# A change to a kernel

A Trainium2 kernel in raw Bass. Each change is traced through the code before it is run; then its result is given, and at the end why.

## The inputs

From the reference program:

~~~python
D_MODEL = 1024
BATCH = 1
SEQ = 512
DEPTH = 1
CHUNK = 64
N_MEM = 256
HEAD_DIM = 64
D_MIX = D_MODEL
FOX_HEADS = D_MIX // 2 // HEAD_DIM
CHK_HEADS = D_MIX // 2 // HEAD_DIM
D_FOX = FOX_HEADS * HEAD_DIM
D_CHK = CHK_HEADS * HEAD_DIM
LEFT_CHUNKS = 8
BAND = (LEFT_CHUNKS + 1) * CHUNK
MAX_REL = 128
N_REL = 2 * MAX_REL + 1
Q_BLOCK = 128
MEM_HEADS = 4
MEM_HEAD_DIM = D_MODEL // MEM_HEADS
D_FF = 4 * D_MODEL
EPS = 1e-6
D_IN = 3 * D_FOX + FOX_HEADS + 3 * D_CHK
DEPTH_2 = 2
N_MIXERS = 2
CONV_WIDTH = 31
HGRN_HEADS = 8
HGRN_DK = D_MODEL // HGRN_HEADS
HGRN_DV = D_MODEL // HGRN_HEADS
FORGET_DIM = HGRN_HEADS * HGRN_DK
D_FF_2 = 4 * D_MODEL
N_CONV_LAYERS = (DEPTH_2 + 1) // 2
N_HGRN_LAYERS = DEPTH_2 // 2
_drawn_inputs = setup_inputs
def setup_inputs(seed=0):
    out = dict(first_inputs(seed))
    for name, value in second_inputs(seed + 1).items():
        if name != "x":
            out[name + "_2"] = value
    return out
def setup_inputs(seed=0):
    import zlib
    import numpy as np
    out = dict(_drawn_inputs(seed))
    spreads = {}
    factors = {'norm1_g_2': 6.932,
     'norm2_g_2': 3.176,
     'ada_b_2': 4.649,
     'conv_dw_b_2': 25.792,
     'conv_ln_g_2': 8.0,
     'conv_ln_b_2': 45.76,
     'hgrn_lb_logits_2': 8.0,
     'hgrn_gn_g_2': 8.0}
    for name, (base, spread) in spreads.items():
        noise = np.random.default_rng([zlib.crc32(name.encode()), seed]).standard_normal(out[name].shape)
        drawn = base * np.exp(spread * noise) if base else spread * noise
        out[name] = __import__('jax').numpy.asarray(drawn.astype(out[name].dtype))
    for name, factor in factors.items():
        out[name] = (out[name] * factor).astype(out[name].dtype)
    return out
~~~

## The kernel

This version passes the check below. Parts that the changes do not touch are left out, as marked.

~~~python
import itertools
from contextlib import ExitStack
import numpy as np
import concourse.bass as bass
from concourse import mybir
F = mybir.dt.float32
FR = mybir.dt.float32r
U32 = mybir.dt.uint32
ALU = mybir.AluOpType
ACT = mybir.ActivationFunctionType
AX = mybir.AxisListType
ADD, MUL, SUB, MAX, MIN = ALU.add, ALU.mult, ALU.subtract, ALU.max, ALU.min
T = 512
KB = 8
EPS = 1e-6
NEG = -1.0e30
NRAW, NSPLIT, NTMP = 2, 3, 5
TAPS = 31
QUADS = 4
# ... lines 20 to 25 stand in the diff
for _name, _w in [("mix_pre", 8), ("bf", 1), ("eps", 1), ("mix_out", 8), ("mix_post", 8), ("mem_kv", 8), ("mem_pre", 8), ("mem_post", 8),
                  ("ff_pre", 8), ("ff_post", 8), ("n1", 16), ("n2", 16), ("ada_b", 96), ("dw", 8 * TAPS),
                  ("dw_b", 8), ("ln_g", 8), ("ln_b", 8), ("lbl", 16), ("gn", 8), ("final", 8), ("c", 8)]:
# ... lines 29 to 32 left out
ROOT, SILU, SIGMOID = "natural_log_exp_and_others", "silu_and_others", "sigmoid_and_others"
# ... lines 34 to 36 left out
    def up(self, *key, by=1):
        self.value += by
        self.of[key] = self.value
        return self.sem, by
    def at(self, *key):
        return self.sem, self.of[key] if self.counted else 0
# ... lines 43 to 45 left out
    def wait_ge(self, sem, value):
        if self.e is not None and self.met.get(id(sem), 0) < value:
            self.met[id(sem)] = value
            self.e.wait_ge(sem, value)
# ... lines 50 to 52 left out
    def wait_ge(self, sem, value):
        return self
class Slots:
    def __init__(self, n):
        self.free = [(i, ()) for i in range(n)]
    def get(self):
        return self.free.pop(0)
    def put(self, i, *events):
        self.free.append((i, events))
def run(gen):
    for _ in gen:
        pass
def weave(main, side, ratio, start=0.0):
    acc = start
    for _ in main:
# ... lines 68 to 72 left out
    for _ in side:
# ... lines 74 to 89 left out
def stagger(gens, gap):
    gens, live, more, n = iter(gens), [], True, 0
    while more or live:
        if more and n % gap == 0:
            g = next(gens, None)
            if g is None:
                more = False
# ... lines 97 to 103 left out
def alongside(rounds, work, rates):
    due, left = 0.0, True
    for i, _ in enumerate(rounds):
        due += rates[min(i, len(rates) - 1)]
        while left and due > 0.5:
            size = next(work, None)
            left = size is not None
            due -= size or 0.0
    for _ in work:
        pass
def direct(blk):
# ... lines 115 to 120 stand in the diff
        self.made, self.owed, self.due = 0, [], []
        self.lin, self.obk, self.tmps = Slots(6), Slots(2), Slots(NTMP)
        self.acc, self.nsq, self.tail, self.direct, self.rstd_free = (), 0, None, None, ()
        self.ncol, self.nbusy, self.hidden = 0, 0, None
        self.to_add, self.beside = None, None
        self.build()
# ... lines 127 to 136 stand in the diff
            self.lows()
        return n
# ... lines 139 to 145 stand in the diff
    def paced(self, work):
        for size in work:
# ... lines 148 to 154 left out
    def last_low(self):
# ... lines 156 to 166 stand in the diff
                for j, b in late:
                    self.lin.put(b, *ev(tag, j, b))
                late.clear()
                self.last_low()
        c = 0
# ... lines 172 to 178 stand in the diff
            for m0 in range(0, span, 128 * group):
                parts = []
                for m in range(m0, m0 + 128 * group, 128):
# ... lines 182 to 194 stand in the diff
                if before is not None and len(late) + len(parts) >= hold:
                    before()
                    before = None
                late += [(p["j"], p["b"]) for p in parts]
                if not lag:
                    flush()
                yield width / T
            c += span
        flush()
    def fresh_tm(self, tag, name, k0, c0, src, ev):
        n = self.take(name, k0, c0, 256)
        parts = []
# ... lines 207 to 209 left out
        self.do("lin_tm", n=n, src=src, parts=parts, ks=range(KB))
        self.piece_done[n] = parts[-1]["key"]
        for p in parts:
# ... lines 213 to 248 stand in the diff
            self.direct = None
        else:
            b, after = self.lin.get()
            total, tail, key = self.acc, self.tail, ("mm", "sum", tag)
            self.tail = None
# ... lines 254 to 260 stand in the diff
            b, after = self.lin.get()
            self.do("busy", tag=tag, n=busy, b=b, after=after)
            self.lin.put(b, ("mm", "busy", tag))
            self.acc = (("mm", "busy", tag),)
# ... lines 265 to 267 left out
        s, free = self.tmps.get()
        b, after = self.direct_bank
# ... lines 270 to 282 left out
        w, blk, id_ = 128 * (i + 1), 4 * g + p, (g, p, i)
# ... lines 284 to 288 left out
        wait = []
# ... lines 290 to 304 left out
        wait = []
# ... lines 306 to 308 left out
        for u, free in zip(us, wait):
# ... lines 310 to 352 left out
    def post_pre(self, tag, nxt, src):
# ... lines 354 to 386 left out
        self.rstd_free = (("dve", "post", tag, KB - 1),)
    def x_event(self, tag, j):
# ... lines 389 to 398 stand in the diff
            held = s
        self.do("mod_lo", tag=tag, j=KB - 1, s=held)
        self.tmps.put(held, ("lo", tag, KB - 1))
        self.rstd_free = (("dve", "mod", tag, KB - 1),)
    def ffn(self, tag, w1, r1, w2, r2, src, scaled, ev2):
        def to_hidden(q):
            def ev(t, j, b):
                s, free = self.tmps.get()
                self.do("hidden", tag=tag, lin=t, q=q, j=j, b=b, s=s, after=free, scaled=scaled)
                self.last_low()
                self.hidden = dict(tag=tag, q=q, j=j, s=s)
                if scaled:
                    self.rstd_free = (("dve", "relu", tag, q, j),)
                self.tmps.put(s, ("lo", tag, q, j))
                return (("dve" if scaled else "act", "relu", tag, q, j),)
            return ev
        for q in range(4):
            yield from self.linear((tag, 1, q), w1, r1, 1024 * q, 1024, src, to_hidden(q),
                                   before=(lambda: self.close(tag, 1024)) if scaled and q == 0 else None,
                                   fresh=4 if q == 0 else 0, hold=5)
# ... lines 419 to 430 stand in the diff
        do = self.do
        self.lslots, self.pslots = Slots(6), Slots(4)
        self.ob, self.chead = {}, {}
        self.made = 1
        src = ("h", "mix")
        def first_squares(j):
            for x in (j, j + 1):
                if x < 5:
# ... lines 439 to 445 stand in the diff
                        do("tail", j=x, s=self.tail[0], t=s)
                        self.tmps.put(s, ("dve", "tail", x))
# ... lines 448 to 464 left out
            def ev(t, j, b):
                do("ev_q", lin=t, j=j, b=b, blk=base + j)
                return (("dve", "q", base + j),)
            return ev
        def to_k(base):
            def ev(t, j, b):
                do("ev_k", lin=t, j=j, b=b, blk=base + j)
                self.rstd_free = (("dve", "k", base + j),)
                return (("dve", "k", base + j),)
            return ev
        def to_v(g):
            def ev(t, i, c, b, key):
                do("ev_v", lin=key, g=g, i=i, c=c, b=b)
                return (("act", "v", g, i, c),)
# ... lines 479 to 533 left out
        self.rstd_free = (("dve", "ynorm", KB - 1),)
        def to_block(tag):
            def ev(t, j, b):
                if j == KB - 1:
                    self.square(tag, j, ("bank", b), (("mm", "lin", t, j),), last=True)
                do("ev_block", tag=tag, lin=t, j=j, b=b)
                if j < KB - 1:
                    self.square(tag, j, ("ymix", j), (("act", "y", tag, j),))
                return (("act", "y", tag, j),)
# ... lines 543 to 578 left out
        run(stagger((munit(h, i) for h in range(4) for i in range(4)), 1))
# ... lines 580 to 582 left out
            def ev(t, j, b):
                do("ev_y", q=q, lin=t, j=j, b=b)
                who = "act" if q == 0 else "dve"
                if q == 3:
                    self.square("ff_post", j, ("yff", j), ((who, "y", q, j),), last=j == KB - 1)
                return ((who, "y", q, j),)
# ... lines 589 to 614 left out
        src = ("h", "c1")
# ... lines 616 to 621 left out
            def ev(t, j, b):
                s, free = self.tmps.get()
                do("ev_u", lin=t, b=b, s=s, a=abank[blk], blk=blk, after=free)
                self.tmps.put(s, ("dve", "u", blk))
                return (("act", "sig", blk),)
# ... lines 627 to 670 left out
        for blk in range(KB):
# ... lines 672 to 711 left out
        last = taps_pe(KB - 1)
# ... lines 713 to 717 left out
        db, free = self.lin.get()
# ... lines 719 to 726 left out
        b, after = self.lin.get()
# ... lines 728 to 731 left out
        self.acc = (("mm", "mean"),)
# ... lines 733 to 740 left out
        self.rstd_free = (("dve", "lng", KB - 1),)
# ... lines 742 to 746 left out
        src = ("h", "r1")
# ... lines 748 to 764 left out
                def ev(t, j, b):
                    do("sig_z", lin=t, h=h, d=d, b=b, after=xfree[x])
                    self.after(2, lambda: do("ev_z", h=h, d=d, qs=st["qs"]))
                    if d == 1:
                        def then():
                            (s, free), (keys, kfree) = self.tmps.get(), self.tmps.get()
                            do("keysum", h=h, s=s, after=free)
                            do("gather", h=h, g=1, s=keys, after=kfree)
                            head[h] = (s, st["qs"], keys)
                        self.after(2, then)
                    return (("act", "hf", h, d),)
# ... lines 776 to 781 left out
        ends, gslot, normed = {}, {}, set()
# ... lines 783 to 786 left out
        def sums(h):
            b, free = self.lin.get()
            do("hsum", h=h, b=b, after=free)
            ends[h]["b"] = b
        def end(past):
            h = past["h"]
            do("hnorm", **past)
            self.obk.put(past["o"], ("dve", "ho", h))
            normed.add(h)
            gate_out(h)
        def scan(h):
# ... lines 798 to 805 left out
            for lev in range(8):
# ... lines 807 to 811 left out
                if lev < 5:
                    keys, free = self.tmps.get()
# ... lines 814 to 822 left out
                if past and lev == 1:
                    sums(h - 1)
# ... lines 825 to 831 stand in the diff
                b, free = self.lin.get()
# ... lines 833 to 842 left out
        def to_g(h):
            def ev(t, j, b):
                s, free = self.tmps.get()
                do("sig_g", lin=t, h=h, b=b, s=s, after=free)
                def then():
# ... lines 848 to 856 stand in the diff
            if h + 1 < KB:
                yield from project(h + 1)
            if h in values_at:
                yield from self.linear_tm(("hv", values_at[h]), "hgrn_in", 0, 3072 + 256 * values_at[h], 256, src, to_hv,
                                          keep=True)
            for g in gates_at.get(h, ()):
                yield from self.linear(("hg", g), "hgrn_in", 0, 4096 + 128 * g, 128, src, to_g(g), nc_=128, lag=True,
                                       keep=True)
# ... lines 865 to 868 left out
        for _ in range(12 + lead):
            next(first)
        for h in range(KB - 1):
            size = 12 + (8 if h in values_at else 4 * len(gates_at[h])) - (lead if h == 0 else 0)
            alongside(scan(h), self.paced(beside_scan(h)) if h else first, [size / sum(pace) * p for p in pace])
        last = scan(KB - 1)
        alongside((next(last) for _ in range(7)), self.paced(beside_scan(KB - 1)), [16 / 7.3 * p for p in pace])
        def split(j):
# ... lines 877 to 902 stand in the diff
        def sem(name):
            return ctx.enter_context(nc.semaphore(name))
# ... lines 905 to 919 left out
        s_mm = Flag(sem("s_psum_ready"))
        s_whi, s_wlo, s_wlo_pool = (Flag(sem(f"s_weight_{n}")) for n in ("high", "low", "low_by_pool"))
        s_hi, s_lo = Flag(sem("s_block_high")), Flag(sem("s_block_low"))
        s_act, s_dve, s_pool = Flag(sem("s_act_tile")), Flag(sem("s_dve_tile")), Flag(sem("s_pool_tile"))
        flags = {"mm": s_mm, "act": s_act, "dve": s_dve, "pool": s_pool, "hi": s_hi, "lo": s_lo}
        LANDED = 16
        xT = sb(ctx, "xT", [128, KB, T])
        hH = sb(ctx, "hH", [128, KB, T], FR)
        hL = sb(ctx, "hL", [128, KB, T], FR)
        raw = sb(ctx, "raw", [128, NRAW, 2048])
        wH = sb(ctx, "wH", [128, NSPLIT, 2048], FR)
        wL = sb(ctx, "wL", [128, NSPLIT, 2048], FR)
        tmp = sb(ctx, "tmp", [128, NTMP, T])
        rstd = sb(ctx, "rstd", [128, T])
        nacc = sb(ctx, "nacc", [128, T])
# ... lines 935 to 937 left out
        mod = sb(ctx, "mod", [128, 96])
        modA = sb(ctx, "modA", [128, 32])
        ident, ones = cst[:, 0:128], cst[:, 128:256]
        banks = [ctx.enter_context(nc.psum_tensor(f"bank{i}", [128, T], F)) for i in range(8)]
        def vc(name, j):
            return vec[:, VEC[name] + j:VEC[name] + j + 1]
# ... lines 944 to 952 left out
        with ExitStack() as st:
            st.enter_context(nc.sbuf_tensor("keep", [128, 26, T], F))
# ... lines 955 to 974 left out
            ho = sb(st, "ho", [128, KB, T])
# ... lines 976 to 989 left out
        def block(name, j):
            if name in ("ymix", "bank"):
                return ymix[j] if name == "ymix" else banks[j][:]
            return {"xT": xT, "qk": qk, "yff": yff}[name][:, j, :]
# ... lines 994 to 996 left out
        def low(n):
            return s_wlo_pool if by_pool(n) else s_wlo
# ... lines 999 to 1015 left out
        def modcol(lay, seg, j):
            return mod[:, 48 * lay + 8 * seg + j:48 * lay + 8 * seg + j + 1]
        def modgain(lay, i, j):
            return modA[:, 16 * lay + 8 * i + j:16 * lay + 8 * i + j + 1]
# ... lines 1020 to 1026 left out
        def event(ev):
            if ev[0] == "x":
                return s_x[ev[1]], LANDED
            if ev[0] == "rows":
                return s_rows, LANDED
            return flags[ev[0]].at(*ev[1:])
# ... lines 1033 to 1036 left out
        def levels(h, lev):
# ... lines 1038 to 1042 left out
            low = view(hT, T0, [[512, 2], [2 * g, n]])
# ... lines 1044 to 1047 left out
        def tensor_program(pe):
            mm = pe.e.matmul
            for it in plan.items:
# ... lines 1051 to 1054 left out
                                                          "level8", "hout", "hsum", "square_mm") else ():
                    pe.wait_ge(*event(ev))
# ... lines 1057 to 1066 stand in the diff
                                for ev in p["after"]:
                                    pe.wait_ge(*event(ev))
# ... lines 1069 to 1074 stand in the diff
                            i = mm(out, wL[:, s, m:m + 128], xh[:, k, 0:width], start=False, stop=k == KB - 1)
                            if k == KB - 1:
                                i.then_inc(*s_mm.up(*p["key"]))
# ... lines 1078 to 1108 left out
                elif kind == "close" and it["total"] is not None:
                    pe.wait_ge(s_cst, LANDED)
# ... lines 1111 to 1121 stand in the diff
                    m.then_inc(*s_mm.up("busy", it["tag"]))
                elif kind == "square_mm":
                    pe.wait_ge(*s_act.at("sqm", it["tag"], it["j"]))
                    mm(banks[it["b"]][:], ones, tmp[:, it["s"], :], start=it["j"] == 0, stop=it["j"] == KB - 1).then_inc(
# ... lines 1126 to 1275 left out
        def scalar_program(act):
            do = act.e.activation
            held = [None]
            def tables(name):
                if held[0] != name:
                    held[0] = name
                    act.e.preload_act_table_set(name)
# ... lines 1283 to 1287 left out
            for it in plan.items:
# ... lines 1289 to 1304 left out
                elif kind == "split0":
                    j = it["j"]
                    act.wait_ge(s_x[j // 2], LANDED)
# ... lines 1308 to 1317 stand in the diff
                    act.wait_ge(s_vec0, LANDED)
                    do(out, banks[it["b"]][:, 0:4], ACT.Ln, bias=vc("eps", 0), scale=1.0 / 1024).then_inc(
                        *s_act.up("rows", it["tag"]))
# ... lines 1321 to 1327 stand in the diff
                        act.wait_ge(*s_pool.at("bias", (0, 7, 3)))
# ... lines 1329 to 1341 stand in the diff
                    act.wait_ge(*event(plan.x_event(it["tag"], it["j"])))
                    do(tmp[:, it["s"], :], xT[:, it["j"], :], ACT.Square).then_inc(*s_act.up("sqm", it["tag"], it["j"]))
# ... lines 1344 to 1359 left out
                elif kind == "soft_exp":
                    for u in it["us"]:
                        c = u["c"]
                        nm, rs = small[:, c + 1:c + 2], small[:, c + 2:c + 3]
                        L = Lb[:, u["l"], 0:u["w"]]
# ... lines 1365 to 1458 left out
                elif kind == "ada_sum":
# ... lines 1460 to 1465 left out
                    for q in range(4):
                        act.e.dma_start(mod[:, 16 * ch + 4 * q:16 * ch + 4 * q + 4],
                                        view(arow, 0, [[4, 128], [1, 4]], p0=32 * q, parts=1)).then_inc(s_mod, LANDED)
# ... lines 1469 to 1476 stand in the diff
                    tables(SIGMOID)
# ... lines 1478 to 1625 left out
                elif kind == "sig_g":
                    for ev in it["after"]:
                        act.wait_ge(*event(ev))
                    tables(SIGMOID)
                    act.wait_ge(*s_mm.at("lin", it["lin"], 0))
# ... lines 1631 to 1642 stand in the diff
                kind = it["kind"]
                if kind == "weight_lo":
                    n = it["n"]
                    if n >= len(plan.pieces) or by_pool(n):
# ... lines 1647 to 1655 stand in the diff
                    dve.wait_ge(s_first[q // 2], LANDED)
                    dve.wait_ge(*s_whi.at(0, q))
                    e.tensor_tensor(wL[:, 0, c], raw[:, 0, c], wH[:, 0, c].bitcast(F), SUB).then_inc(*s_wlo.up(0, q))
# ... lines 1659 to 1676 left out
                    e.scalar_tensor_tensor(out=qk[:, it["blk"], :], in0=banks[it["b"]][:], scalar=0.125, in1=rstd[:],
                                           op0=MUL, op1=MUL).then_inc(*s_dve.up("q", it["blk"]))
# ... lines 1679 to 1683 left out
                    e.tensor_tensor(qk[:, 8 + it["blk"], :], banks[it["b"]][:], rstd[:], MUL).then_inc(
                        *s_dve.up("k", it["blk"]))
# ... lines 1686 to 1696 left out
                    e.scalar_tensor_tensor(out=g, in0=z, scalar=0.0, in1=g, op0=MAX, op1=ADD).then_inc(*s_dve.up("gate", 5))
                    dve.wait_ge(*s_dve.at("gate", 5))
                    e.tensor_tensor_scan(z, g, g, 0.0, ADD, ALU.bypass).then_inc(*s_dve.up("gate", 6))
# ... lines 1700 to 1741 left out
                    e.tensor_copy(qk[:, it["blk"], :], banks[6 + it["o"]][:]).then_inc(*s_dve.up("y", it["blk"]))
# ... lines 1743 to 1850 left out
                elif kind == "ada_mod":
# ... lines 1852 to 1856 left out
                    for lay, i, nm, seg in ((0, 0, "n1", 1), (0, 1, "n2", 4), (1, 0, "n1", 1), (1, 1, "n2", 4)):
                        m0, o = 48 * lay + 8 * seg, 16 * lay + 8 * i
                        if m0 // 16 == ch:
                            dve.wait_ge(*s_dve.at("mod", ch))
                            e.scalar_tensor_tensor(out=modA[:, o:o + 8], in0=mod[:, m0:m0 + 8], scalar=1.0,
                                                   in1=vec[:, VEC[nm] + 8 * lay:VEC[nm] + 8 * lay + 8],
                                                   op0=ADD, op1=MUL).then_inc(*s_dve.up("modA", lay, i))
                elif kind == "mod":
                    tag, j = it["tag"], it["j"]
# ... lines 1866 to 1875 stand in the diff
                    dve.wait_ge(*s_hi.at(tag, j))
                    e.scalar_tensor_tensor(out=hL[:, j, :], in0=tmp[:, it["s"], :], scalar=modcol(lay, 3 * i, j),
                                           in1=hH[:, j, :].bitcast(F), op0=ADD, op1=SUB).then_inc(*s_lo.up(tag, j))
                elif kind == "resid":
                    j = it["j"]
# ... lines 1881 to 1888 stand in the diff
                    dve.wait_ge(*s_mm.at("lin", ("a", blk), 0))
                    dve.wait_ge(*event(plan.x_event("ff_post", KB - 1)))
                    dve.wait_ge(*event(plan.x_event("ff_post", KB - 2)))
# ... lines 1892 to 1905 left out
                        e.scalar_tensor_tensor(out=yc[:, blk, :] if it["last"] else y, in0=uc[:, blk, k:k + T], scalar=w,
                                               in1=y, op0=MUL, op1=ADD).then_inc(*s_dve.up("tap", blk, k))
# ... lines 1908 to 2005 left out
                    e.tensor_tensor(low, low, up, MUL).then_inc(*s_dve.up("low", h, lev))
# ... lines 2007 to 2024 left out
                elif kind == "gate_out":
                    h = it["h"]
                    dve.wait_ge(*s_dve.at("hg", h))
                    dve.wait_ge(*s_dve.at("ho", h))
                    e.tensor_tensor(ho[:, h, :], ho[:, h, :], tmp[:, it["s"], :], MUL).then_inc(*s_dve.up("hog", h))
                elif kind == "ho_split":
# ... lines 2031 to 2041 stand in the diff
            for it in plan.items:
                kind = it["kind"]
                if kind == "weight_lo":
                    n = it["n"]
                    if n >= len(plan.pieces) or not by_pool(n):
# ... lines 2047 to 2056 stand in the diff
                        pool.wait_ge(*event(ev))
                    e.tensor_tensor(nacc[:], nacc[:], tmp[:, it["s"], :], ADD).then_inc(*s_pool.up("acc", it["tag"], it["j"]))
# ... lines 2059 to 2078 left out
                elif kind == "post_x" and it["pool"]:
# ... lines 2080 to 2083 left out
                        pool.wait_ge(s_x[j // 2], LANDED)
# ... lines 2085 to 2090 stand in the diff
                    e.memset(uc[:, :, 0:15], 0.0).then_inc(*s_pool.up("pad", 0))
                    e.memset(uc[:, :, T + 15:T + 31], 0.0).then_inc(*s_pool.up("pad"))
# ... lines 2093 to 2121 left out
        def sync_program(sp):
# ... lines 2123 to 2138 left out
            for it in plan.items:
# ... lines 2140 to 2181 left out
                elif kind == "masks":
                    sp.wait_ge(*event(plan.x_event("m1x", KB - 1)))
# ... lines 2184 to 2190 stand in the diff
        for program in programs:
# ... lines 2192 to 2196 left out
        def _(eng):
            sync_program(Lane(eng))
        @block_.gpsimd
        def _(eng):
            pool_program(Lane(eng))
        @block_.vector
        def _(eng):
            vector_program(Lane(eng))
        @block_.scalar
        def _(eng):
# ... lines 2207 to 2220 left out
        k0 = conv_first(b)
# ... lines 2222 to 2225 left out
    parts = [_columns(x["g_mix_pre"][0]), bf, np.full((128, 1), EPS, f32), _columns(x["g_fox_out"][0]), _columns(x["g_chk_out"][0]),
             _columns(x["g_mix_post"][0]), _columns(x["g_mem_kv"][0]), _columns(x["g_mem_pre"][0]),
             _columns(x["g_mem_post"][0]), _columns(x["g_ff_pre"][0]), _columns(x["g_ff_post"][0]),
             _columns(x["norm1_g_2"].reshape(-1)), _columns(x["norm2_g_2"].reshape(-1)),
             _columns(x["ada_b_2"].reshape(-1)), dw, _columns(x["conv_dw_b_2"][0]), _columns(x["conv_ln_g_2"][0]),
             _columns(x["conv_ln_b_2"][0]), _columns(x["hgrn_lb_logits_2"].reshape(-1)),
# ... lines 2232 to 2266 left out
~~~

## The check

Each version is built for the chip and then run in the instruction-level simulator with its race detector on. The run must end, and the outputs must be finite and agree with the reference within bounds. A version can fail by a data race, a semaphore race, a deadlock, NaN or inf, wrong values, a read of memory that it has not written, or a refusal by the build. The simulator fills memory that was never written with NaN and refuses most reads of bytes that still belong to an earlier tile.

## Change 1, to the kernel above

~~~diff
--- before.py
+++ after.py
@@ -20,6 +20,7 @@
 BY_POOL = (0, 2, 4, 5)
 BUSY = 4
 EARLY = 6
+OUT_POOL = 2
 RW, RM = 1.4, 0.52
 VEC = {}
 _n = 0
@@ -115,6 +116,8 @@
     return blk in (0, KB - 1)
 def conv_first(blk):
     return 15
+def cols(fine):
+    return ((slice(0, T // 2), (0,)), (slice(T // 2, T), ())) if fine else ((slice(0, T), ()),)
 class Schedule:
     def __init__(self):
         self.items, self.pieces, self.piece_done = [], [], {}
@@ -127,10 +130,10 @@
     def do(self, kind, **kw):
         kw["kind"] = kind
         self.items.append(kw)
-    def take(self, name, k0, c0, nc_, ahead=True):
+    def take(self, name, k0, c0, nc_, ahead=True, keep=False):
         n = len(self.pieces)
         self.pieces.append((name, k0, c0, nc_))
-        self.lows()
+        self.lows(1 if keep else 99)
         if ahead:
             self.highs(n + NSPLIT)
         if n == 0:
@@ -139,7 +142,7 @@
     def highs(self, n):
         while self.made < n:
             self.do("weight_hi", n=self.made)
-            self.owed.append(self.made)
+            self.owed += [(self.made, 0), (self.made, 1)]
             self.made += 1
     def after(self, steps, then):
         self.due.append([steps, then])
@@ -156,11 +159,11 @@
         if self.hidden is not None:
             self.do("hidden_lo", **self.hidden)
             self.hidden = None
-    def lows(self):
-        for n in self.owed:
-            self.do("weight_lo", n=n)
-        self.owed.clear()
-    def linear(self, tag, name, k0, c0, ncols, src, ev, width=T, nc_=256, before=None, lag=False, fresh=0, hold=1, keep=False, ahead=True):
+    def lows(self, most=99):
+        for n, x in self.owed[:most]:
+            self.do("weight_lo", n=n, x=x)
+        del self.owed[:most]
+    def linear(self, tag, name, k0, c0, ncols, src, ev, width=T, nc_=256, before=None, lag=False, fresh=0, hold=1, keep=False, step=2, ahead=True):
         late = []
         def flush():
             if before is None:
@@ -172,7 +175,7 @@
         while c < ncols:
             group = fresh if c == 0 and fresh else 1
             span = max(nc_, 128 * group)
-            ns = [self.take(name, k0, c0 + c + x, nc_, ahead=ahead and x == 0) for x in range(0, span, nc_)]
+            ns = [self.take(name, k0, c0 + c + x, nc_, ahead=ahead and x == 0, keep=keep) for x in range(0, span, nc_)]
             if self.beside is not None:
                 self.beside()
                 self.beside = None
@@ -182,13 +185,13 @@
                     b, after = self.lin.get()
                     parts.append(dict(n=ns[m // nc_], m=m % nc_, b=b, after=after, key=("lin", tag, (c + m) // 128),
                                       j=(c + m) // 128))
-                for k in range(0, KB, 2):
-                    self.do("lin", nc=nc_, src=src, width=width, parts=parts, ks=(k, k + 1))
-                    if k < 6:
+                for k in range(0, KB, step):
+                    self.do("lin", nc=nc_, src=src, width=width, parts=parts, ks=range(k, k + step))
+                    if k + step < KB:
                         yield width / T
                         flush()
-                    if k == 2 and not keep:
-                        self.lows()
+                    if k == 2:
+                        self.lows(1 if keep else 99)
                 for x, n in enumerate(ns):
                     if m0 < nc_ * (x + 1) <= m0 + 128 * group:
                         self.piece_done[n] = parts[-1]["key"]
@@ -213,36 +216,36 @@
             self.lin.put(p["b"], *ev(tag, p["i"], 0, p["b"], p["key"]))
     def linear_tm(self, tag, name, k0, c0, ncols, src, ev, width=T, keep=False):
         for c in range(0, ncols, 256):
-            n = self.take(name, k0, c0 + c, 256)
+            n = self.take(name, k0, c0 + c, 256, keep=keep)
             for i in range(width // 128):
                 b, after = self.lin.get()
                 parts = [dict(i=i, b=b, after=after, key=("lin", tag, c, i))]
                 self.do("lin_tm", n=n, src=src, parts=parts, ks=range(4))
                 yield 1.0
-                if i == 1 and not keep:
-                    self.lows()
+                if i == 1:
+                    self.lows(1 if keep else 99)
                 self.do("lin_tm", n=n, src=src, parts=parts, ks=range(4, KB))
                 if i == width // 128 - 1:
                     self.piece_done[n] = parts[0]["key"]
                 self.lin.put(b, *ev(tag, i, c, b, parts[0]["key"]))
                 yield 1.0
-    def square(self, tag, j, blk, after, last=False, by="pool"):
+    def square(self, tag, j, blk, after, last=False, by="pool", fine=False):
         if last:
             s, free = self.tmps.get()
             self.tail = (s, ("act", "sq", tag, j))
-            self.do("square", tag=tag, j=j, blk=blk, s=s, after=(*after, *free), add=None)
+            self.do("square", tag=tag, j=j, blk=blk, s=s, after=after, free=free, add=None, fine=fine)
             return
         if self.nsq == 0:
-            self.do("square", tag=tag, j=j, blk=blk, s=None, after=(*after, *self.acc), add=None)
+            self.do("square", tag=tag, j=j, blk=blk, s=None, after=after, free=self.acc, add=None, fine=False)
             self.acc = (("act", "sq", tag, j),)
         else:
             s, free = self.tmps.get()
-            self.do("square", tag=tag, j=j, blk=blk, s=s, after=(*after, *free), add=self.acc, by=by)
+            self.do("square", tag=tag, j=j, blk=blk, s=s, after=after, free=free, add=self.acc, by=by, fine=False)
             self.to_add = dict(tag=tag, j=j, s=s, add=self.acc)
             self.tmps.put(s, (by, "acc", tag, j))
             self.acc = ((by, "acc", tag, j),)
         self.nsq += 1
-    def close(self, tag, size, busy=0, out=None):
+    def close(self, tag, size, busy=0, out=None, fine=False):
         if self.direct is not None:
             b, after, total, tail = self.direct[0], (), None, None
             key = self.direct[1]
@@ -254,7 +257,7 @@
             if tail is not None:
                 self.tmps.put(tail[0], key)
         self.do("close", tag=tag, size=size, b=b, after=after, total=total, tail=tail, key=key, rstd_free=self.rstd_free,
-                out=out)
+                out=out, fine=fine)
         self.lin.put(b, ("act", "ln", tag))
         self.acc, self.nsq = (key,), 0
         if busy:
@@ -389,10 +392,11 @@
         pool = tag == "ff_post" and j in BY_POOL
         return ("pool" if pool else "dve", "x", tag, j)
     def mod_norm(self, tag, before):
-        self.close(tag, 1024, busy=BUSY)
+        fine = before != "ff_post"
+        self.close(tag, 1024, busy=BUSY, fine=fine)
         for j in range(KB):
             s, free = self.tmps.get()
-            self.do("mod", tag=tag, j=j, s=s, after=(*free, self.x_event(before, j)))
+            self.do("mod", tag=tag, j=j, s=s, fine=fine and j == 0, after=(*free, self.x_event(before, j)))
             if j:
                 self.do("mod_lo", tag=tag, j=j - 1, s=held)
                 self.tmps.put(held, ("lo", tag, j - 1))
@@ -419,12 +423,12 @@
             yield from self.linear((tag, 2, q), w2, r2 + 1024 * q, 0, 1024, ("hid", tag, q), ev2(q))
     def to_x(self, tag, gate, before, last, part=0):
         def ev(t, j, b):
-            self.do("resid", tag=tag, part=part, lin=t, gate=gate, j=j, b=b,
+            self.do("resid", tag=tag, part=part, lin=t, gate=gate, j=j, b=b, fine=last and j == KB - 1,
                     after=(self.x_event(before, j) if part == 0 else ("dve", "x", (tag, part - 1), j),))
             key = ("dve", "x", tag if last else (tag, part), j)
             self.items[-1]["key"] = key
             if last:
-                self.square(tag, j, ("xT", j), (key,), last=j == KB - 1)
+                self.square(tag, j, ("xT", j), (key,), last=j == KB - 1, fine=j == KB - 1)
             return (key,)
         return ev
     def build(self):
@@ -439,7 +443,7 @@
                     self.square("mix", x, ("xT", x), (("x", x // 2),))
                 else:
                     s, free = self.tmps.get()
-                    do("square", tag="mix", j=x, blk=("xT", x), s=s, after=(("x", x // 2), *free), add=None)
+                    do("square", tag="mix", j=x, blk=("xT", x), s=s, after=(("x", x // 2),), free=free, add=None, fine=False)
                     if x == 5:
                         self.tail = (s, ("dve", "tail", 7))
                     else:
@@ -825,7 +829,7 @@
                 if past and lev == 4:
                     do("hroot", **past)
                     self.lin.put(past["b"], ("act", "hln", h - 1))
-                if past and lev == 6:
+                if past and lev == 6 and h < KB - 1:
                     end(past)
                 yield
             for up in range(2):
@@ -848,9 +852,13 @@
                     do("ev_g", h=h, b=b, s=s)
                     gslot[h] = s
                     gate_out(h)
-                self.after(2, then)
+                if h == KB - 1:
+                    final.append(then)
+                else:
+                    self.after(2, then)
                 return (("dve", "hg", h),)
             return ev
+        final = []
         values_at = {0: 1, 2: 2, 4: 3}
         gates_at = {1: (0,), 3: (1,), 5: (2,), 6: (3,), 7: (4, 5, 6, 7)}
         def beside_scan(h):
@@ -877,26 +885,45 @@
             do("ho_split", j=j, after=(("mm", *self.piece_done[last_h]),))
         last_h = len(self.pieces) - 1
         self.lows()
-        for j in range(KB - 1):
+        out = self.linear("hgrn_out", "hgrn_out", 0, 0, 1024, ("h", "ho"), self.to_x("r1x", (1, 2), "m1x", True), fresh=4,
+                          step=1)
+        for j in range(3):
             split(j)
-        out = self.linear("hgrn_out", "hgrn_out", 0, 0, 1024, ("h", "ho"), self.to_x("r1x", (1, 2), "m1x", True), fresh=4)
-        for _ in range(2):
-            next(last)
-            next(out)
+        next(last)
+        for j in range(3, KB - 2):
+            split(j)
+        final[0]()
+        end(ends[KB - 2])
+        split(KB - 2)
+        next(out)
+        next(out)
+        next(last)
+        next(out)
+        next(out)
+        next(last)
+        next(out)
         run(last)
+        sums(KB - 1)
         next(out)
-        sums(KB - 1)
         do("hroot", **ends[KB - 1])
         self.lin.put(ends[KB - 1]["b"], ("act", "hln", KB - 1))
         end(ends[KB - 1])
         split(KB - 1)
         run(out)
         self.mod_norm("m2", "r1x")
-        run(self.ffn("mlp2", "mlp1", 1024, "mlp2", 4096, ("h", "m2"), False,
-                     lambda q: self.to_x("m2x", (1, 5), "r1x", q == 3, q)))
-        self.close("final", 1024)
-        for j in range(KB):
-            do("out", j=j)
+        def to_last(q):
+            add = self.to_x("m2x", (1, 5), "r1x", q == 3, q)
+            def ev(t, j, b):
+                keys = add(t, j, b)
+                if q == 3 and 2 < j < 3 + OUT_POOL:
+                    do("out_gain", j=j - 3)
+                return keys
+            return ev
+        run(self.ffn("mlp2", "mlp1", 1024, "mlp2", 4096, ("h", "m2"), False, to_last))
+        b, free = self.lin.get()
+        self.close("final", 1024, out=(b, free), fine=True)
+        for j in (2, 3, 0, 4, 5, 1, 6, 7):
+            do("out", j=j, rb=b)
 def build_program(nc, a):
     plan = Schedule()
     with ExitStack() as ctx:
@@ -1057,10 +1084,6 @@
                 if kind == "lin":
                     nc_, width, src = it["nc"], it["width"], it["src"]
                     xh, xl = operand(src)
-                    for p in it["parts"]:
-                        x = it["ks"][0] // 2 if p["n"] == 0 else 1
-                        pe.wait_ge(*s_whi.at(p["n"], x))
-                        pe.wait_ge(*low(p["n"]).at(p["n"], x))
                     for k in it["ks"]:
                         if k == 0:
                             for p in it["parts"]:
@@ -1069,6 +1092,9 @@
                         pe.wait_ge(*s_hi.at(*src[1:], k))
                         pe.wait_ge(*s_lo.at(*src[1:], k))
                         for p in it["parts"]:
+                            x = k // 2 if p["n"] == 0 else 1
+                            pe.wait_ge(*s_whi.at(p["n"], x))
+                            pe.wait_ge(*low(p["n"]).at(p["n"], x))
                             out, s, m = banks[p["b"]][:, 0:width], p["n"] % NSPLIT, nc_ * k + p["m"]
                             mm(out, wH[:, s, m:m + 128], xh[:, k, 0:width], start=k == 0, stop=False)
                             mm(out, wH[:, s, m:m + 128], xl[:, k, 0:width], start=False, stop=False)
@@ -1111,11 +1137,12 @@
                     for ev in it["total"]:
                         pe.wait_ge(*event(ev))
                     out, tail = banks[it["b"]][:], it["tail"]
-                    m = mm(out, ones, nacc[:], start=True, stop=tail is None)
-                    if tail is not None:
-                        pe.wait_ge(*event(tail[1]))
-                        m = mm(out, ones, tmp[:, tail[0], :], start=False, stop=True)
-                    m.then_inc(*s_mm.up("sum", it["tag"]))
+                    for c, end in cols(it["fine"]):
+                        m = mm(out[:, c], ones, nacc[:, c], start=True, stop=tail is None)
+                        if tail is not None:
+                            pe.wait_ge(*event((*tail[1], *end)))
+                            m = mm(out[:, c], ones, tmp[:, tail[0], c], start=False, stop=True)
+                        m.then_inc(*s_mm.up("sum", it["tag"], *end))
                 elif kind == "busy":
                     for i in range(it["n"]):
                         m = mm(banks[it["b"]][:], ones, xT[:, 0, :] if it.get("x") else nacc[:], start=True, stop=True)
@@ -1308,10 +1335,14 @@
                     act.wait_ge(s_vec0, LANDED)
                     do(hH[:, j, :], xT[:, j, :], ACT.Copy, scale=vc("mix_pre", j)).then_inc(*s_hi.up("mix", j))
                 elif kind == "square":
-                    for ev in it["after"]:
+                    for ev in it["free"]:
                         act.wait_ge(*event(ev))
                     out = nacc[:] if it["s"] is None else tmp[:, it["s"], :]
-                    do(out, block(*it["blk"]), ACT.Square).then_inc(*s_act.up("sq", it["tag"], it["j"]))
+                    for c, end in cols(it["fine"]):
+                        for ev in it["after"]:
+                            act.wait_ge(*event((*ev, *end)))
+                        do(out[:, c], block(*it["blk"])[:, c], ACT.Square).then_inc(
+                            *s_act.up("sq", it["tag"], it["j"], *end))
                 elif kind == "close_rows":
                     out = small[:, 224:228]
                     act.wait_ge(*s_mm.at("rows", it["tag"]))
@@ -1321,7 +1352,6 @@
                     act.wait_ge(*s_act.at("rows", it["tag"]))
                     do(out, out, ACT.Exp, scale=-0.5).then_inc(*s_act.up("row_rstd", it["tag"]))
                 elif kind == "close":
-                    act.wait_ge(*event(it["key"] if it["key"][0] == "mm" else ("mm", *it["key"])))
                     r = rstd[:]
                     if it["tag"] == "fox":
                         r = yr[:]
@@ -1329,13 +1359,21 @@
                     else:
                         for ev in it["rstd_free"]:
                             act.wait_ge(*event(ev))
-                    do(r, banks[it["b"]][:], ACT.Ln, bias=vc("eps", 0), scale=1.0 / it["size"]).then_inc(
-                        *s_act.up("ln", it["tag"]))
-                    act.wait_ge(*s_act.at("ln", it["tag"]))
+                    root = banks[it["out"][0]][:] if it["out"] else r
                     for ev in it["out"][1] if it["out"] else ():
                         act.wait_ge(*event(ev))
-                    do(banks[it["out"][0]][:] if it["out"] else r, r, ACT.Exp, scale=-0.5).then_inc(
-                        *s_act.up("rstd", it["tag"]))
+                    for c, end in cols(it["fine"]):
+                        act.wait_ge(*event((*it["key"], *end)))
+                        do(r[:, c], banks[it["b"]][:, c], ACT.Ln, bias=vc("eps", 0), scale=1.0 / it["size"]).then_inc(
+                            *s_act.up("ln", it["tag"], *end))
+                        act.wait_ge(*s_act.at("ln", it["tag"], *end))
+                        do(root[:, c], r[:, c], ACT.Exp, scale=-0.5).then_inc(*s_act.up("rstd", it["tag"], *end))
+                    if it["tag"] == "final":
+                        do(r, r, ACT.Exp, scale=-0.5).then_inc(*s_act.up("rstd_sb", "final"))
+                elif kind == "out_gain":
+                    j = it["j"]
+                    act.wait_ge(*s_act.at("sq", "m2x", j))
+                    do(xT[:, j, :], xT[:, j, :], ACT.Copy, scale=vc("final", j)).then_inc(*s_act.up("out_gain", j))
                 elif kind == "square_mm":
                     for ev in it["free"]:
                         act.wait_ge(*event(ev))
@@ -1469,8 +1507,10 @@
                 elif kind == "mod":
                     tag, j = it["tag"], it["j"]
                     lay, i = MODS[tag]
-                    act.wait_ge(*s_dve.at("mod", tag, j))
-                    do(hH[:, j, :], tmp[:, it["s"], :], ACT.Identity, bias=modcol(lay, 3 * i, j)).then_inc(*s_hi.up(tag, j))
+                    for c, end in cols(it["fine"]):
+                        act.wait_ge(*s_dve.at("mod", tag, j, *end))
+                        do(hH[:, j, c], tmp[:, it["s"], c], ACT.Identity, bias=modcol(lay, 3 * i, j)).then_inc(
+                            *s_hi.up(tag, j, *end))
                 elif kind == "ev_u":
                     for ev in it["after"]:
                         act.wait_ge(*event(ev))
@@ -1631,12 +1671,12 @@
                     do(tmp[:, it["s"], :], banks[it["b"]][:], ACT.Sigmoid).then_inc(*s_act.up("sg", it["h"]))
                 elif kind == "ho_split":
                     j = it["j"]
-                    if j == 0:
-                        tables(ROOT)
                     for ev in it["after"]:
                         act.wait_ge(*event(ev))
                     act.wait_ge(*s_dve.at("hog", j))
                     do(hH[:, j, :], ho[:, j, :], ACT.Copy).then_inc(*s_hi.up("ho", j))
+                    if j == KB - 2:
+                        tables(ROOT)
         def vector_program(dve):
             e = dve.e
             for it in plan.items:
@@ -1647,9 +1687,10 @@
                         continue
                     r, s, w = piece(n)
                     dve.wait_ge(*landed(n))
-                    for x, c in enumerate((slice(0, w // 2), slice(w // 2, w))):
-                        dve.wait_ge(*s_whi.at(n, x))
-                        e.tensor_tensor(wL[:, s, c], raw[:, r, c], wH[:, s, c].bitcast(F), SUB).then_inc(*s_wlo.up(n, x))
+                    x = it["x"]
+                    c = slice(w // 2 * x, w // 2 * x + w // 2)
+                    dve.wait_ge(*s_whi.at(n, x))
+                    e.tensor_tensor(wL[:, s, c], raw[:, r, c], wH[:, s, c].bitcast(F), SUB).then_inc(*s_wlo.up(n, x))
                 elif kind == "first_lo":
                     q = it["q"]
                     c = slice(512 * q, 512 * q + 512)
@@ -1866,10 +1907,11 @@
                     lay, i = MODS[tag]
                     for ev in it["after"]:
                         dve.wait_ge(*event(ev))
-                    dve.wait_ge(*s_act.at("rstd", tag))
                     dve.wait_ge(*s_dve.at("modA", lay, i))
-                    e.scalar_tensor_tensor(out=tmp[:, it["s"], :], in0=xT[:, j, :], scalar=modgain(lay, i, j), in1=rstd[:],
-                                           op0=MUL, op1=MUL).then_inc(*s_dve.up("mod", tag, j))
+                    for c, end in cols(it["fine"]):
+                        dve.wait_ge(*s_act.at("rstd", tag, *end))
+                        e.scalar_tensor_tensor(out=tmp[:, it["s"], c], in0=xT[:, j, c], scalar=modgain(lay, i, j),
+                                               in1=rstd[:, c], op0=MUL, op1=MUL).then_inc(*s_dve.up("mod", tag, j, *end))
                 elif kind == "mod_lo":
                     tag, j = it["tag"], it["j"]
                     lay, i = MODS[tag]
@@ -1881,8 +1923,10 @@
                     dve.wait_ge(*s_mm.at("lin", it["lin"], j))
                     for ev in it["after"]:
                         dve.wait_ge(*event(ev))
-                    e.scalar_tensor_tensor(out=xT[:, j, :], in0=banks[it["b"]][:], scalar=modcol(*it["gate"], j),
-                                           in1=xT[:, j, :], op0=MUL, op1=ADD).then_inc(*s_dve.up(*it["key"][1:]))
+                    for c, end in cols(it["fine"]):
+                        e.scalar_tensor_tensor(out=xT[:, j, c], in0=banks[it["b"]][:, c], scalar=modcol(*it["gate"], j),
+                                               in1=xT[:, j, c], op0=MUL, op1=ADD).then_inc(
+                            *s_dve.up(*it["key"][1:], *end))
                 elif kind == "ev_u":
                     blk = it["blk"]
                     dve.wait_ge(*s_act.at("sig", blk))
@@ -2031,11 +2075,11 @@
                     j = it["j"]
                     dve.wait_ge(*s_hi.at("ho", j))
                     e.tensor_tensor(hL[:, j, :], ho[:, j, :], hH[:, j, :].bitcast(F), SUB).then_inc(*s_lo.up("ho", j))
-                elif kind == "out":
+                elif kind == "out" and it["j"] >= OUT_POOL:
                     j = it["j"]
                     dve.wait_ge(*s_act.at("rstd", "final"))
                     dve.wait_ge(*event(plan.x_event("m2x", j)))
-                    e.scalar_tensor_tensor(out=xT[:, j, :], in0=xT[:, j, :], scalar=vc("final", j), in1=rstd[:],
+                    e.scalar_tensor_tensor(out=xT[:, j, :], in0=xT[:, j, :], scalar=vc("final", j), in1=banks[it["rb"]][:],
                                            op0=MUL, op1=MUL).then_inc(*s_dve.up("out", j))
         def pool_program(pool):
             e = pool.e
@@ -2047,10 +2091,11 @@
                         continue
                     r, s, w = piece(n)
                     pool.wait_ge(*landed(n))
-                    for x, c in enumerate((slice(0, w // 2), slice(w // 2, w))):
-                        pool.wait_ge(*s_whi.at(n, x))
-                        e.tensor_tensor(wL[:, s, c], raw[:, r, c], wH[:, s, c].bitcast(F), SUB).then_inc(
-                            *s_wlo_pool.up(n, x))
+                    x = it["x"]
+                    c = slice(w // 2 * x, w // 2 * x + w // 2)
+                    pool.wait_ge(*s_whi.at(n, x))
+                    e.tensor_tensor(wL[:, s, c], raw[:, r, c], wH[:, s, c].bitcast(F), SUB).then_inc(
+                        *s_wlo_pool.up(n, x))
                 elif kind == "square" and it["add"] is not None and it["by"] == "pool":
                     pool.wait_ge(*s_act.at("sq", it["tag"], it["j"]))
                     for ev in it["add"]:
@@ -2085,6 +2130,11 @@
                     else:
                         pool.wait_ge(*event(plan.x_event("mem_post" if tag == "ff_post" else "mix_post", j)))
                     e.tensor_tensor(xT[:, j, :], xT[:, j, :], y, ADD).then_inc(*s_pool.up("x", tag, j))
+                elif kind == "out" and it["j"] < OUT_POOL:
+                    j = it["j"]
+                    pool.wait_ge(*s_act.at("rstd_sb", "final"))
+                    pool.wait_ge(*s_act.at("out_gain", j))
+                    e.tensor_tensor(xT[:, j, :], xT[:, j, :], rstd[:], MUL).then_inc(*s_pool.up("out", j))
                 elif kind == "pads":
                     pool.wait_ge(*event(plan.x_event("ff_post", KB - 1)))
                     pool.wait_ge(*event(plan.x_event("ff_post", KB - 2)))
@@ -2184,7 +2234,7 @@
                     dma(msk[:], a["masks"]).then_inc(s_msk, LANDED)
                 elif kind == "out":
                     j = it["j"]
-                    sp.wait_ge(*s_dve.at("out", j))
+                    sp.wait_ge(*(s_pool if j < OUT_POOL else s_dve).at("out", j))
                     dma(a["out"][:, j, :], xT[:, j, :]).then_inc(s_out, LANDED)
             sp.wait_ge(s_out, LANDED * KB)
         programs = (tensor_program, scalar_program, vector_program, pool_program, sync_program)
~~~

### Trace

1. The hunks in order.
- `OUT_POOL = 2` and `cols(fine)`: halves 0:256 with suffix `(0,)` and 256:512 with no suffix.
- `take`, `highs`, `lows`: low weights are owed in halves `(n, x)`, and one half is popped per call under `keep`.
- `linear` gains `step`; `linear_tm` passes `keep`.
- `square` gains `free` and `fine`, and `close` gains `fine`; `mod_norm` and `to_x` set `fine`.
- `scan`, `to_g` and the tail of `build`: `end(6)` and the last gate move, and the generator `out` is created earlier.
- `to_last`, `out_gain` and `close("final", out=...)`: `rstd` goes to a PSUM bank and to SBUF.
- PE: the weight waits move inside the k loop, and `close` runs by halves into one bank.
- ACT: `square`, `close` and `mod` by halves; `out_gain` is new; the ROOT table load moves.
- DVE and Pool: `weight_lo` by half; `mod` and `resid` by halves; `out` split between them. SP waits on the matching flag.

2. Low weights: can a half be missing when PE needs it? Let `owed` be empty at the first `keep` piece n. `take` pops nothing, and `highs(n + 3)` owes (n+2,0) and (n+2,1). At k == 2 the first half is emitted; the take of n+1, if it too has `keep` and `ahead` and `owed` is left alone in between, emits the second before owing n+3. Both halves of n+2 are therefore issued before piece n+2 is used. A 256-column `keep` piece goes through `linear_tm`, which pops one half in `take` and one at i == 1. The later `self.lows()` drains everything. Slot and whi waits are unchanged: `dve.wait_ge(*s_whi.at(n, x))`.

3. PE weight waits: for n == 0, x was `ks[0] // 2` and is now `k // 2`, the same for pairs. For other pieces x stays 1. Each wait stands before the `mm` that reads the slot.

4. End of the scan: can `out` reach an unsplit block? Splits 0 to 5 are issued, then `final[0]()`, `end(ends[6])` and `split(6)`. With `step=1`, the `next(out)` calls give k = 0, 1, then 2, 3, then 4, and after `run(last)` and `sums(7)`, k = 5. Blocks 6 and 7 come in `run(out)`, after `split(7)`. The first `next(out)` takes four of six `lin` banks, leaving two for the scan and `sums`, as before. The h = 6 gate is deferred two steps, and head 7's four-step gate projection follows it. `final` is filled because `alongside` drains its work. `gate_out`'s body is left out.

5. Moved ROOT load: `ho_split` is a Copy, which the Trainium skill places in every set. `tables(ROOT)` after j == 6 precedes `hroot` of head 7. Whether `hroot` calls `tables` itself is left out.

6. The final output: who orders `out_gain`? It is emitted after blocks 3 and 4 of part q == 3, for j = 0 and 1. It waits on `("sq","m2x",j)`, and that square waited on the residual's DVE key. Pool then waits on `out_gain` and `rstd_sb`. It reads `xT` and `rstd`, both in SBUF, so the engine is legal. DVE's `out` has one PSUM input, `banks[rb]`, after the full `("rstd","final")`. `rb` is never returned, so nothing overwrites it. The in-place `do(r, r, ACT.Exp, ...)` follows both Ln waits. SP uses `s_pool` for j < 2 and `s_dve` otherwise.

7. Half events: do all the suffixed names exist? `resid` at j == 7 raises `("x", tag, 7, 0)` and then `("x", tag, 7)`. The fine square waits on each and raises `("sq", tag, 7, 0)` and the full key. PE's `event((*tail[1], *end))` matches those. `mod_norm` sets `fine` false for `ff_post`, whose last square is not seen to be halved. The key in `close` must now start with "mm"; the same key is put into `self.acc`, where `event` needs a flag name in front, so the dropped prefix case does not bite there.

8. Fine `mod` at j == 0: DVE raises half 0, ACT writes `hH[:, 0, 0:256]`, then the rest. PE and `mod_lo` wait for the unsuffixed key, so both halves are present. Could ACT overwrite `hH` under PE's old reads? The half rstd depends on `("x", tag, 7, 0)`, which follows PE's last output group. That closes it.

9. Fine `close` on PE. The code is
`for c, end in cols(it["fine"]): m = mm(out[:, c], ones, nacc[:, c], start=True, ...)`, with `out = banks[it["b"]][:]`. Trip 0 writes columns 0:256 of bank b and raises `("sum", tag, 0)` on the tail matmul. Trip 1 at once writes columns 256:512 of the same bank b; its only wait is for the second half of the square, before the tail matmul.
On ACT, `act.wait_ge(*event((*it["key"], *end)))` with end = (0,) lets `do(r[:, c], banks[it["b"]][:, c], ACT.Ln, ...)` read columns 0:256.
Are the bytes shared? No, 0:256 and 256:512 are disjoint. Does `start=True` in trip 1 harm the first half? It clears bits, not data, and that group is finished.
Is the bank shared? Yes: 512 fp32 are one 2 KiB bank, on all four quadrants.

10. Does anything order trip 1 after Ln of half 0? PE has no wait on `("ln", tag, 0)`. Its tail wait is on `sq`, which ACT issues before the close, so that wait does not hold PE back until the Ln. On ACT, nothing makes the first Ln wait for the full `sum`. PE writes and ACT reads one bank and quadrant with no order between them. The Trainium skill says a TensorE write and a ScalarE read there collide even at disjoint columns, and that the guard must be by bank, not by address. Old code waited for the whole sum before Ln, so it had no such overlap.

11. The same pattern recurs in the final close and in every `mod_norm` whose `before` is not `ff_post`. The output bank `rb` does not share it: ACT alone writes it, and DVE waits for the last half.

12. Weighing: the weights, scan, gate, output and half-event changes hold as far as printed. The one fault is the half-wise sum, where PE fills the second half of a bank while ACT takes the first. It is expected at the first fine close, because nothing orders trip 1 against ACT's first Ln. The forecast is a PSUM bank conflict. The doubt is that the bytes are disjoint, so a detector going purely by address would let it through with right values.

Verdict before the run: it fails with a data race (chance of passing: 45 in 100).

### Result

The version failed with a data race.

~~~text
PsumBankConflict: PSUM bank conflict (core 0): Activation READ(bank4) and the earlier PE WRITE(bank4) both use PSUM bank 4, partitions 0-31, and nothing orders them: the earlier instruction is PE instruction #4552 and engine Activation is only synchronized with PE instructions through #4550.
Prior Instruction I-13067 :  PE Matmult wait:S[s_act_tile]>=346 out=[dt.float32@bank4_set+256:[[512, 128], [1, 256]]] in=[dt.float32@tmp_set+768:[[2560, 128], [1, 256]], dt.float32@cst_set+128:[[256, 128], [1, 128]]] start_tensor_calc=False stop_tensor_calc=True tile_size=(128, 128) tile_position=(0, 0)  update:S[s_psum_ready]++1
Current Instruction I-6501 : ACT Activation wait:S[s_psum_ready]>=378 out=[dt.float32@rstd_set:[[512, 128], [1, 256]]] in=[dt.float32@bank4_set:[[512, 128], [1, 256]], dt.float32@vec_set+9:[[506, 128], [1, 1]], 0.0009765625, 0] func=ActivationFunctionType.Ln  update:S[s_act_tile]++1
~~~

## Trying a fix

Steps 9 and 10 found it. PE #4552, at `bank4_set+256` with start False and stop True, is trip 1's tail `mm`; ACT's Ln on columns 0:256 waits `s_psum_ready>=378`, covering only #4550. PE must await ("ln", tag, 0) before trip 1; this one line also covers step 11's closes.

~~~diff
--- before.py
+++ after.py
@@ -1139,4 +1139,6 @@
                     out, tail = banks[it["b"]][:], it["tail"]
                     for c, end in cols(it["fine"]):
+                        if it["fine"] and not end:
+                            pe.wait_ge(*s_act.at("ln", it["tag"], 0))
                         m = mm(out[:, c], ones, nacc[:, c], start=True, stop=tail is None)
                         if tail is not None:
~~~

The Ln raises its flag once its read of the first half is done, so neither matmul of trip 1 can meet it in the bank; the second Ln already waits for the full sum. The new risk is a cycle, but the first Ln needs only sum half 0 and events issued earlier in the plan. The larger doubt is a second fault in the rearranged scan tail or final output, much of which is left out. Chance of passing: 80 in 100.

The patched version failed with a data race.

~~~text
RaceCondition: Single-core race (core 0)
WRITE(rstd) without proper synchronization with prior op READ(rstd) which is Activation instruction #1315, but this WRITE is only synchronized with Activation instructions through #1314.
Prior Instruction I-7718 : ACT Activation wait:S[s_act_tile]>=664 out=[dt.float32@bank3_set+256:[[512, 128], [1, 256]]] in=[dt.float32@rstd_set+256:[[512, 128], [1, 256]], 0, -0.5, 0] func=ActivationFunctionType.Exp  update:S[s_act_tile]++1
Current Instruction I-7719 : ACT Activation out=[dt.float32@rstd_set:[[512, 128], [1, 512]]] in=[dt.float32@rstd_set:[[512, 128], [1, 512]], 0, -0.5, 0] func=ActivationFunctionType.Exp  update:S[s_act_tile]++1
~~~

### A second try, on top of the first

The bank conflict is gone; the run reaches the final close and shows a fault that it hid. ACT #1315 is the root Exp of the second half: it reads `rstd_set+256` and writes `bank3_set+256`. The next ACT instruction is `do(r, r, ACT.Exp, scale=-0.5)` for `rstd_sb`, which overwrites all 512 columns of `rstd` and carries no wait. Order is known only through #1314, the second Ln, which the root Exp itself waited on (`s_act_tile>=664`). Step 6 counted the two Ln waits but not the root Exps as readers of `r`. The added `if it["tag"] == "final":` write set it off. It must wait for ("rstd", "final"), the flag of #1315, whose count also covers the half-0 Exp. In other closes each root Exp is in place, with no second writer. `out_gain` already waits for its square.

~~~diff
--- before.py
+++ after.py
@@ -1372,4 +1372,5 @@
                         do(root[:, c], r[:, c], ACT.Exp, scale=-0.5).then_inc(*s_act.up("rstd", it["tag"], *end))
                     if it["tag"] == "final":
+                        act.wait_ge(*s_act.at("rstd", "final"))
                         do(r, r, ACT.Exp, scale=-0.5).then_inc(*s_act.up("rstd_sb", "final"))
                 elif kind == "out_gain":
~~~

The wait is on a flag raised by the instruction just before it on the same engine, so both reads of `rstd` finish before the overwrite and no cycle can form. No count or space changes. What remains untested is short: the eight `out` steps, where Pool waits for `rstd_sb` and `out_gain`, DVE for the full root, and SP for each engine's flag. Wrong values from the rearranged tail would show only at the end of the run. Chance of passing: 90 in 100.

The patched version passed the check.

Both messages are gone and the outputs agree; the patched version was not run on a chip. The waits cure both faults, but the one on PE gives up the overlap of half 1's matmuls with the first `Ln`. "In other closes each root Exp is in place" is not borne out: the kernel before the change already had `banks[it["out"][0]][:] if it["out"] else r`, so a left-out close likely names a bank. The second write is confined to "final".

## Why change 1 failed

The deciding rule comes from the message and the PSUM skill page: order is needed by bank × quadrant, and disjoint columns do not help. One `Ln` behind one whole sum kept these lines safe before.

The second fault has another rule, borne out by the second message: a write needs order after earlier reads of the same bytes, even when both instructions are on one engine. A wait on the value that a reader consumed does not say that the reader itself has finished. The run shows that the race detector asks for this order; it does not show that a chip would give wrong values there. Before the change the final `close` had a single in-place `Exp`, so no second instruction overwrote `rstd` behind a reader.

For the bank, the chip has the same hazard: the skill page says a TensorE write against a ScalarE read there raises `PSUM_COLLISION`, with mostly wrong data read, when the accesses overlap in time.

The trace in hindsight. The forecast was right. Steps 9 and 10 decided it. The result settles step 12's doubt: the checker works by bank and quadrant, so disjoint bytes do not escape. Step 12's "The one fault" is false, since the second run showed another, and so is its claim that the output changes hold as far as printed: the lines of that fault are in the printed diff. Step 6 closed the in-place `Exp` by the `Ln` waits alone; it did not ask about the preceding `Exp` still reading `r`, where the patched version adds a wait. Steps 4 and 5 rest partly on left-out code (`gate_out`, `hroot`), as they say. Step 7's dropped "mm" prefix also rests on unseen code that sets `self.direct`; the patched version keeps that line and passes. The fine closes of step 11 run through the same loop, so they get the PE wait too.

To carry over. When a matmul result is split into column halves so that another engine can start on the first, check that the second half is written in a different PSUM bank or waits for that read; disjoint columns of one bank still conflict in the same quadrant. When an instruction overwrites bytes, check that it is ordered after every earlier reader of them, also a reader on the same engine.
